# A change to a kernel

A Trainium2 kernel in raw Bass. Each change is traced through the code before it is run; then its result is given, and at the end why.

## The inputs

From the reference program:

~~~python
D_MODEL = 1024
BATCH = 1
SEQ = 512
DEPTH = 1
DEC_BATCH = 1
DEC_SEQ = 1024
PAST_LEN = 128
HEAD_DIM = 64
N_HEADS = D_MODEL // HEAD_DIM
A_HEADS = N_HEADS // 2
A_KV_HEADS = 2
A_GROUP = A_HEADS // A_KV_HEADS
A_RADIUS = 128
B_HEADS = N_HEADS - A_HEADS
B_DILATIONS = ((128, 1), (512, 4), (2048, 16))
A_WIDTH = A_HEADS * HEAD_DIM
A_KV_WIDTH = A_KV_HEADS * HEAD_DIM
B_WIDTH = B_HEADS * HEAD_DIM
MIX_WIDTH = A_WIDTH + B_WIDTH
IN_WIDTH = A_WIDTH + 2 * A_KV_WIDTH + 3 * B_WIDTH
N_EXPERTS = 16
N_GROUPS = 4
EXPERTS_PER_GROUP = N_EXPERTS // N_GROUPS
TOP_K = 2
D_EXPERT = 256
D_SHARED = 256
DEEPNORM_ALPHA = (2 * DEPTH) ** 0.25
DEEPNORM_BETA = (8 * DEPTH) ** -0.25
LN_EPS = 1e-5
RMS_EPS = 1e-6
kernel_name = "hybrid_bidir_window_dilated_moe_encoder"
_drawn_inputs = setup_inputs
def setup_inputs(seed: int = 0) -> dict:
    key = jax.random.key(seed)
    ks = jax.random.split(key, 22)
    nrm = jax.random.normal
    f32 = jnp.float32
    col_scale = jnp.concatenate([
        jnp.ones((A_WIDTH + A_KV_WIDTH,), f32),
        jnp.full((A_KV_WIDTH,), DEEPNORM_BETA, f32),
        jnp.ones((2 * B_WIDTH,), f32),
        jnp.full((B_WIDTH,), DEEPNORM_BETA, f32)])
    return {
        "x_prompt": nrm(ks[0], (BATCH, SEQ, D_MODEL), f32),
        "x_sample": nrm(ks[1], (DEC_BATCH, DEC_SEQ, D_MODEL), f32),
        "w_in": nrm(ks[2], (DEPTH, D_MODEL, IN_WIDTH), f32) * D_MODEL ** -0.5 * col_scale,
        "sink_a": nrm(ks[3], (DEPTH, A_HEADS), f32),
        "norm_a": 1.0 + 0.02 * nrm(ks[4], (DEPTH, A_WIDTH), f32),
        "norm_b": 1.0 + 0.02 * nrm(ks[5], (DEPTH, B_WIDTH), f32),
        "w_out": nrm(ks[6], (DEPTH, MIX_WIDTH, D_MODEL), f32) * MIX_WIDTH ** -0.5 * DEEPNORM_BETA,
        "ln1_g": 1.0 + 0.02 * nrm(ks[7], (DEPTH, D_MODEL), f32),
        "ln1_b": 0.02 * nrm(ks[8], (DEPTH, D_MODEL), f32),
        "w_router": nrm(ks[9], (D_MODEL, N_EXPERTS), f32) * D_MODEL ** -0.5,
        "router_bias": 0.01 * nrm(ks[10], (N_EXPERTS,), f32),
        "w_gate": nrm(ks[11], (DEPTH, N_EXPERTS, D_MODEL, D_EXPERT), f32) * D_MODEL ** -0.5,
        "w_up": nrm(ks[12], (DEPTH, N_EXPERTS, D_MODEL, D_EXPERT), f32) * D_MODEL ** -0.5,
        "w_down": nrm(ks[13], (DEPTH, N_EXPERTS, D_EXPERT, D_MODEL), f32) * D_EXPERT ** -0.5 * DEEPNORM_BETA,
        "ws_gate": nrm(ks[14], (DEPTH, D_MODEL, D_SHARED), f32) * D_MODEL ** -0.5,
        "ws_up": nrm(ks[15], (DEPTH, D_MODEL, D_SHARED), f32) * D_MODEL ** -0.5,
        "ws_down": nrm(ks[16], (DEPTH, D_SHARED, D_MODEL), f32) * D_SHARED ** -0.5 * DEEPNORM_BETA,
        "ln2_g": 1.0 + 0.02 * nrm(ks[17], (DEPTH, D_MODEL), f32),
        "ln2_b": 0.02 * nrm(ks[18], (DEPTH, D_MODEL), f32),
    }
def setup_inputs(seed=0):
    import zlib
    import numpy as np
    out = dict(_drawn_inputs(seed))
    spreads = {}
    factors = {}
    for name, (base, spread) in spreads.items():
        noise = np.random.default_rng([zlib.crc32(name.encode()), seed]).standard_normal(out[name].shape)
        drawn = base * np.exp(spread * noise) if base else spread * noise
        out[name] = __import__('jax').numpy.asarray(drawn.astype(out[name].dtype))
    for name, factor in factors.items():
        out[name] = (out[name] * factor).astype(out[name].dtype)
    return out
~~~

## The kernel

This version passes the check below. Parts that the changes do not touch are left out, as marked.

~~~python
import numpy as np
import concourse.bass as bass
from concourse import mybir
from contextlib import ExitStack
FP32 = mybir.dt.float32
FP32R = mybir.dt.float32r
I32 = mybir.dt.int32
U32 = mybir.dt.uint32
ALU = mybir.AluOpType
ACT = mybir.ActivationFunctionType
AX = mybir.AxisListType
P = 128
D = 1024
KD = D // P
SEQS = ((0, 512), (512, 1024))
TOKENS = 1536
TILES = TOKENS // P
HD = 64
PAIRS = 4
OW = HD + 2
NE = 16
NGRP = 4
DE = 256
# ... lines 24 to 33 left out
SLOT_TILES = (2 * TOKENS + NE * (RT - 1)) // RT // 2 * 2 + 2
# ... lines 35 to 37 left out
COLS = SLOT_TILES * 2
THIRD = 2 * TILES // 3
# ... lines 40 to 42 left out
GT = 512
# ... lines 44 to 57 stand in the diff
    slopes = np.exp2(-8.0 * h / 16).astype(np.float32)
    p = np.arange(P)[:, None]
    hd8 = np.float32(8.0)
    def table(step, ok, slope, mult=None):
# ... lines 62 to 75 left out
    row = np.zeros((P, 512), np.float32)
# ... lines 77 to 84 left out
def encoder_layer(nc, x, w_in, sink, norm_a, norm_b, w_out, ln1_g, ln1_b, w_router, router_bias,
                  w_gate, w_up, w_down, ws_gate, ws_up, ws_down, ln2_g, ln2_b,
                  tab_a, tab_1, tab_2, const, out):
    vb_d = nc.dram_tensor("vb_scratch", (TOKENS, 512), FP32, kind="Internal").ap()
    vb1_d = nc.dram_tensor("vb1_scratch", (TOKENS, 512), FP32, kind="Internal").ap()
# ... lines 90 to 95 stand in the diff
            return ctx.enter_context(nc.sbuf_tensor(name, list(shape), I32))
        def cut(tensor):
            at = [0]
            def take(*dims):
                n = int(np.prod(dims))
                v = tensor[:, at[0]:at[0] + n]
                at[0] += n
                assert at[0] <= tensor.shape[1], (tensor.name, at[0])
                if len(dims) == 2:
                    v = v.rearrange("p (a b) -> p a b", b=dims[1])
                if len(dims) == 3:
                    v = v.rearrange("p (a b c) -> p a b c", b=dims[1], c=dims[2])
                return v
            def move(word):
                at[0] = word
            return take, move
        keep = ctx.enter_context(nc.sbuf_tensor("keep", [P, 1089], FP32))
        take, _ = cut(keep)
# ... lines 114 to 121 left out
        gains = take(KD)
# ... lines 123 to 137 left out
        def split_pair(stack, name, words):
            return [stack.enter_context(nc.sbuf_tensor(name + part, [P, words], FP32R))
                    for part in ("_hi", "_lo")]
        def whole(t, w):
# ... lines 142 to 148 stand in the diff
            with ExitStack() as part:
                Q4_t = part.enter_context(nc.sbuf_tensor("Q4", [P, 2 * GT], FP32R))
# ... lines 151 to 156 left out
            with ExitStack() as part:
                wv_hi, wv_lo = split_pair(part, "w_v", KD * 640)
                a_work = part.enter_context(nc.sbuf_tensor("a_work", [P, 3 * D + KD * 640], FP32))
                take, _ = cut(a_work)
# ... lines 161 to 166 stand in the diff
            tB_t = phase.enter_context(nc.sbuf_tensor("tB", [P, 2 * 256 + 2 * 384], FP32))
            Q0_t = phase.enter_context(nc.sbuf_tensor("Q0", [P, 4 * GT], FP32R))
            KB_t = phase.enter_context(nc.sbuf_tensor("KB", [P, 2 * TOKENS], FP32R))
            Q1_t = phase.enter_context(nc.sbuf_tensor("Q1", [P, 4 * GT], FP32R))
            KA, KB = (t[:].rearrange("p (h n) -> p h n", h=2) for t in (KA_t, KB_t))
# ... lines 172 to 176 left out
            b_work = phase.enter_context(nc.sbuf_tensor("b_work", [P, 7088], FP32))
# ... lines 178 to 181 left out
            probT = take(2, 384)
# ... lines 183 to 205 stand in the diff
            mR = take(2, 8)
# ... lines 207 to 241 stand in the diff
            cmp_ = take(TILES, NE)
# ... lines 243 to 264 left out
            spare = take(COLS)
            steps = take(STEPS)
# ... lines 267 to 281 stand in the diff
        zjunk = take(D)
# ... lines 283 to 287 left out
        bank = [ctx.enter_context(nc.psum_tensor(f"bank{b}", [P, 512], FP32)) for b in range(8)]
# ... lines 289 to 295 stand in the diff
            lg_made lg_ready lgexp_done
# ... lines 297 to 301 left out
        S = {n: ctx.enter_context(nc.semaphore(n)) for n in names}
# ... lines 303 to 347 left out
        BLOCKS = [(0, g) for g in range(3)] + [(k, g) for g in range(3) for k in (1, 2)]
# ... lines 349 to 361 left out
        HEAD = [(0, 0, 8, 0, 4), (2, 0, 3, 5, 7), (1, 0, 8, 8, 12), (2, 3, 8, 13, 18)]
        PLAN = proj_plan(HEAD + [(3, 0, 8, 19, 23), (4, 0, 8, 24, 29), (5, 0, 8, 31, 40), (6, 0, 8, 41, 51), (7, 0, 8, 52, 61),
                                 (8, 0, 8, 62, 71)])
        PLAN_LAST = proj_plan(HEAD + [(3, 0, 8, 19, 22), (4, 0, 8, 23, 28), (5, 0, 8, 30, 46)])
# ... lines 366 to 389 left out
        def _(sp):
# ... lines 391 to 447 left out
            def dup(n, what, g, slot, keys):
                wait("proj_ready", n + 1)
                cols = slice(GT * g, GT * g + GT)
                for half in range(2):
                    rows = slice(HD * half, HD * half + HD)
                    for part in range(2):
# ... lines 454 to 457 left out
                        else:
# ... lines 459 to 464 stand in the diff
                sp.dma_start(rbias, router_bias.partition_broadcast(P)).then_inc(S["wr_loaded"], 16)
                for c in range(2):
                    sp.dma_start(nsink[:, c:8:2], sink[4 * c:4 * c + 4].partition_broadcast(P),
                                 allow_slow_non_contiguous=True).then_inc(S["wr_loaded"], 16)
# ... lines 469 to 489 stand in the diff
            sp.dma_start(tA, tab_a[0]).then_inc(S["ta_loaded"], 16)
# ... lines 491 to 509 left out
            def pair(i, last):
# ... lines 511 to 522 left out
                wait("qk_made", i * UNITS + 16)
# ... lines 524 to 534 stand in the diff
                    sp.dma_start(tA, tab_a[i + 1]).then_inc(S["ta_loaded"], 16)
                dup_pair(3, i)
# ... lines 537 to 550 stand in the diff
# ... lines 551 to 554 left out
# ... lines 555 to 567 stand in the diff
                store_o(7, i)
                if not last:
# ... lines 570 to 572 left out
# ... lines 573 to 581 stand in the diff
                store_o(8, i)
            od_ld, xr_ld = (S["od_ld0"], S["od_ld1"]), (S["xr_ld0"], S["xr_ld1"])
            for i in range(PAIRS):
# ... lines 585 to 591 stand in the diff
                    sp.dma_start(raw_gu[:, k, f], w.rearrange("(k p) f -> p k f", p=P)[:, k, :])\
                      .then_inc(S["wg_ld1" if half else "wg_ld0"], 16)
            def load_raw_d(w):
                sp.dma_start(raw_d, w.rearrange("(k p) n -> p k n", p=P)).then_inc(S["wd_ld"], 16)
            def c_step(t, s, ok):
                if ok(2) and not (isinstance(t, int) and t < 2):
# ... lines 598 to 617 stand in the diff
# ... lines 618 to 620 left out
            for q in range(EARLY):
                for h in range(2):
# ... lines 623 to 633 stand in the diff
# ... lines 634 to 638 left out
            sp.wait_ge(S["wg_lo"], KD)
# ... lines 640 to 684 left out
        def _(pe):
# ... lines 686 to 690 left out
            def three(o, w_hi, w_lo, x_hi, x_lo, first, last):
                nc.tensor.matmul(o, w_hi, x_hi, start=first, stop=False)
                nc.tensor.matmul(o, w_hi, x_lo, start=False, stop=False)
                return nc.tensor.matmul(o, w_lo, x_hi, start=False, stop=last)
# ... lines 695 to 786 left out
            def proj_steps(g, i, last):
                for n, k in (PLAN_LAST if last else PLAN).get(g, []):
                    if k == 0:
                        pe.wait_ge(S["proj_ready"], GROUPS * i + (PRE + (1 if n == 1 else 0 if n == 2 else n - 1)))
                        if n in (1, 6, 7):
                            pe.wait_ge(S["wq_lo"], i * 6 + (8, 10, 12)[(1, 6, 7).index(n)])
                    what, group, slot = PROJ[n]
# ... lines 794 to 829 stand in the diff
# ... lines 830 to 877 left out
            def rt(t, first=False):
# ... lines 879 to 881 left out
                for k in range(KD):
                    last = nc.tensor.matmul(bank[4][:, 0:NE], x1T[:, k, :], w_rt[:, k, :],
# ... lines 884 to 905 stand in the diff
                    c_step(2 * i + 4 + s, s, lambda d: True, 4)
# ... lines 907 to 1026 left out
        def _(act):
# ... lines 1028 to 1049 left out
            def w_split(n, w):
                act.wait_ge(S["wraw_ld"], n * 32 + 32)
# ... lines 1052 to 1057 stand in the diff
                act.wait_ge(S[f"wv_ld{k}"], 32)
                copy(wv_hi[:, 640 * k:640 * k + 640], raw_v[:, k, :]).then_inc(S["wv_hi"], 1)
            for t in range(TILES):
# ... lines 1061 to 1063 left out
                if t == 4:
# ... lines 1065 to 1070 stand in the diff
            for n in range(PRE - 1):
                if n in (1, 2, 3):
                    act.wait_ge(S["dup_done"], 64 * n)
                if n == 4:
                    act.wait_ge(S["dup_q"], 128)
# ... lines 1076 to 1092 left out
            def results(q, i):
# ... lines 1094 to 1107 stand in the diff
                    if g == (0 if i else 2):
                        act.wait_ge(S["dup_done"], 64 * (i * 3 + (4 if i else 3)))
                        act.wait_ge(S["dup_q"], 128 * (i * 6 + (1 if i else 2)))
# ... lines 1111 to 1115 left out
                    if g in splits(last):
                        m = splits(last)[g]
# ... lines 1118 to 1133 stand in the diff
            def merge_exp(t):
                act.wait_ge(S["merge_need"], t + 1)
                nc.scalar.activation(mD, mD, ACT.Exp).then_inc(S["merge_exp"], 1)
            def squares(t, s, junk=bank[7][:]):
                act.wait_ge(S["merged"], t + 1)
# ... lines 1139 to 1153 left out
            def high(dst, at, step, banks, sem, rows=P):
                view = dst[:].rearrange("p (k c) -> p k c", c=step)[:, at // step:at // step + KD,
# ... lines 1156 to 1164 stand in the diff
            def x1t(t, banks=bank[2:4]):
                act.wait_ge(S["x1T_made"], t + 1)
                two_banks(x1T, banks, S["x1T_ready"])
            def store_x1(t, s):
                act.wait_ge(S["x1_ready"], t + 1)
                act.dma_start(x1_t[t], x1s[:, s, :]).then_inc(S["x1_st1" if s else "x1_st0"], 16)
            def xg_high(q, half, n, banks=bank[2:4]):
                act.wait_ge(S["xgT_made"], 2 * q + half + 1)
# ... lines 1173 to 1186 stand in the diff
                if ok(-1) and ok(0):
                    store_x1(t - 1, 1 - s)
            def gu_high(n_k, k, w):
                nc.scalar.activation(w[0][:, bass.ds(k * 512, 512)], raw_gu.rearrange("p k f -> p (k f)")
                                     [:, bass.ds(k * 512, 512)], ACT.Copy).then_inc(S["wg_hi"], 1)
            x1_t = x1_d.rearrange("(t p) d -> t p d", p=P)
            exps(0, 0, False)
            exps(1, 0, False)
# ... lines 1195 to 1207 stand in the diff
                    c_step(2 * i + 4 + s, s, lambda d: True)
# ... lines 1209 to 1331 left out
        def _(dve):
# ... lines 1333 to 1351 left out
            def proj_low(n, b, mod4):
# ... lines 1353 to 1355 left out
                V.tensor_tensor(lo, sums, plain(hi), ALU.subtract).then_inc(S["proj_ready"], 1)
            xt(0)
            xt(1)
            for k in range(KD):
# ... lines 1360 to 1370 stand in the diff
                    w_split(2, w_k)
            def bias(u, i, last):
                kind, half, q_hi, q_lo, k, n, tab, v = kinds[u]
                if u in (0, 24, 32):
                    dve.wait_ge(S[("ta_loaded", "t1_loaded", "t2_loaded")[kind]], i * 16 + 16)
# ... lines 1376 to 1383 left out
            def pT(u, i):
# ... lines 1385 to 1388 left out
                else:
                    for c, (r, _) in enumerate(v):
# ... lines 1391 to 1401 stand in the diff
                    if (at := unit_at(g + 2, i, last)) is not None:
# ... lines 1403 to 1407 left out
                    for n in range(LAST_GROUPS if last else GROUPS - 1):
                        if end[n] == g - 1:
                            proj_low(GROUPS * i + (PRE + n), (PROJ_BANK_LAST if last else PROJ_BANK)[n], PROJ[n][0] == "k")
# ... lines 1411 to 1420 stand in the diff
                                dve.wait_ge(S["wr_loaded"], 64)
# ... lines 1422 to 1429 left out
            def low(dst, hi, at, step, banks, sem, rows=P):
                dv, hv = (a[:].rearrange("p (k c) -> p k c", c=step)[:, at // step:at // step + KD,
                                                                   at % step:at % step + rows]
                          for a in (dst, hi))
                for c in range(2):
                    last = V.tensor_tensor(dv[:, 4 * c:4 * c + 4, :],
# ... lines 1436 to 1444 stand in the diff
                dve.wait_ge(xr_ld[s], n)
                for c in range(2):
                    last = V.scalar_tensor_tensor(res[:, 512 * c:512 * c + 512], xr[:, s, 512 * c:512 * c + 512],
                                                  ALPHA, banks[c][:], ALU.mult, ALU.add)
                last.then_inc(S["res_done"], 1)
            def ln1_stats(t, s):
                dve.drain()
                for c in range(2):
                    V.bn_stats(bst[:, c, :], res[:, 512 * c:512 * c + 512])
                dve.drain()
                V.bn_aggr(mv[:, s, :], bst.rearrange("p a b -> p (a b)")).then_inc(S["ln_var"], 1)
            def ln1_apply(t, s, n):
                dve.wait_ge(S["ln_rstd"], t + 1)
                if n is not None:
                    dve.wait_ge(x1_st[s], n)
                    dve.wait_ge(S["x1T_made"], t - 1)
                V.scalar_tensor_tensor(res, res, mv[:, s, 0:1], ln1g, ALU.subtract, ALU.mult)
                dve.drain()
                V.scalar_tensor_tensor(x1s[:, s, :], res, rstd[:, s, :], ln1b, ALU.mult, ALU.add)\
                 .then_inc(S["x1_ready"], 1)
# ... lines 1465 to 1487 left out
            def merge_rows(t, s, parts=(0, 1, 2)):
# ... lines 1489 to 1495 left out
                if 2 in parts:
# ... lines 1497 to 1499 left out
                    V.tensor_tensor(om_of(t, s)[:, 512:1024], om_of(t, s)[:, 512:1024], junk2, ALU.add).then_inc(S["merged"], 1)
            def xg_low(q, half, n, banks=bank[2:4]):
                dve.wait_ge(S["xg_hi"], 2 * q + half + 1)
                hi, lo = xg_of(n)
# ... lines 1504 to 1519 stand in the diff
                    ln1_stats(t - 1, 1 - s)
                    ln1_apply(t - 1, 1 - s, None if isinstance(t, int) and t < 3 else (m + s - 1) * 16)
            bias(0, 0, False)
            bias(1, 0, False)
# ... lines 1524 to 1530 stand in the diff
                    c_step(2 * i + 4 + s, s, i + 2, lambda d: True)
# ... lines 1532 to 1801 left out
        def _(pool):
# ... lines 1803 to 1807 left out
            def c_step(t, s, ok, k=None):
                if ok(2):
                    pool.wait_ge(S["squares"], t + 3)
                    rsqrt(rms[:, s, :], ssq[:, s, :], eps_rms).then_inc(S["rms_rstd"], 1)
                if ok(-1):
                    pool.wait_ge(S["ln_var"], t)
                    rsqrt(rstd[:, 1 - s, :], mv[:, 1 - s, 1:2], eps_ln).then_inc(S["ln_rstd"], 1)
                if k is not None:
                    pool.wait_ge(S["wg_hi"], k + 1)
                    w = bass.ds(k * 512, 512)
                    G.tensor_tensor(gu1[1][:, w], raw_gu.rearrange("p k f -> p (k f)")[:, w],
                                    plain(gu1[0][:, w]), ALU.subtract).then_inc(S["wg_lo"], 1)
# ... lines 1820 to 1831 left out
                    end.then_inc(S["q_placed"], 1)
# ... lines 1833 to 1841 stand in the diff
                    c_step(2 * i + 4 + s, s, lambda d: True, 2 * i + 2 + s)
# ... lines 1843 to 1929 left out
~~~

## The check

Each version is built for the chip and then run in the instruction-level simulator with its race detector on. The run must end, and the outputs must be finite and agree with the reference within bounds. A version can fail by a data race, a semaphore race, a deadlock, NaN or inf, wrong values, a read of memory that it has not written, or a refusal by the build. The simulator fills memory that was never written with NaN and refuses most reads of bytes that still belong to an earlier tile.

## Change 1, to the kernel above

~~~diff
--- before.py
+++ after.py
@@ -44,14 +44,16 @@
 PRE = 6
 GROUPS = 9
 LAST_GROUPS = 6
-WO_UNITS = (36, 37, 38, 39, 40, 41, 42, 43, 50, 51, 52, 53, 54, 55, 56, 57)
-MERGES = (46, 57, 62)
-OT_UNIT = 55
-OP_UNIT = 58
-OP_UNITS = 14
-WARM = range(35, 55)
-WARM_BANK = 6
-OT0 = 10752
+WO_LOADS = (14, 16, 18, 20, 31, 33, 35, 37)
+MERGES = (46, 51, 56, 61)
+SQUARES = (51, 56, 61, 66)
+SCALED = (53, 58, 67, 70)
+OT_UNITS = (55, 67)
+OP_PLAN = {58 + n // 2: tuple((0, m) for m in (n, n + 1)) for n in range(0, 16, 2)}
+OP_PLAN.update({69 + n // 2: tuple((1, m) for m in (n, n + 1)) for n in range(0, 6, 2)})
+OP_REST = 6
+RES_UNIT = 66
+EARLY_OP = 2
 BIG = 3.0e38
 def constants():
     h = np.arange(1, 17, dtype=np.float32)
@@ -90,6 +92,7 @@
     o_d = nc.dram_tensor("o_scratch", (TOKENS, 3 * PAIRS * 2 * OW), FP32, kind="Internal").ap()
     x1_d = nc.dram_tensor("x1_scratch", (TOKENS, D), FP32, kind="Internal").ap()
     acc_d = nc.dram_tensor("acc_scratch", (TOKENS + 2 * P, D), FP32, kind="Internal").ap()
+    wo_d = nc.dram_tensor("wo_scratch", (P, 2 * KD * D), FP32, kind="Internal").ap()
     ctx = ExitStack()
     with ctx:
         def isb(name, *shape):
@@ -142,7 +145,7 @@
             return t[:].rearrange("p (k c) -> p k c", c=w)
         def plain(a):
             return a.bitcast(FP32)
-        RAW = 2 * D + KD * D
+        GU = KD * 2 * DE
         with ExitStack() as phase:
             xT_t = phase.enter_context(nc.sbuf_tensor("xT", [P, 2 * KD * TOKENS], FP32R))
             xT = xT_t[:].rearrange("p (g s k n) -> p g s k n", g=3, s=2, k=KD)
@@ -161,6 +164,10 @@
                 xin = take(2, D)
                 vst = take(2, 512)
                 raw_v = take(KD, 640)
+                take, move = cut(a_work)
+                move(3 * D)
+                wo_raw = [take(D) for _ in range(2)]
+                wo_s = [take(D) for _ in range(2)]
             KA_t = phase.enter_context(nc.sbuf_tensor("KA", [P, 2 * TOKENS], FP32R))
             tA_t = phase.enter_context(nc.sbuf_tensor("tA", [P, 2 * 384], FP32))
             stage = split_pair(phase, "stage", GT)
@@ -183,23 +190,19 @@
             ost = [take(4, 2, OW) for _ in range(3)]
             zeros = take(256)
         with ExitStack() as phase:
-            raw_o_t = phase.enter_context(nc.sbuf_tensor("raw_o", [P, KD * D], FP32))
-            raw_o = raw_o_t[:].rearrange("p (k n) -> p k n", n=D)
             w_o_t = phase.enter_context(nc.sbuf_tensor("w_o", [P, 2 * KD * D], FP32R))
             w_o = w_o_t[:].rearrange("p (k s n) -> p k s n", s=2, n=D)
-            ln1_t = phase.enter_context(nc.sbuf_tensor("ln1", [P, 2 * D], FP32))
-            ln1g, ln1b = ln1_t[:, 0:D], ln1_t[:, D:2 * D]
-            with ExitStack() as part:
-                part.enter_context(nc.sbuf_tensor("oT0_space", [P, OT0], FP32))
-                oT0_hi, oT0_lo = split_pair(part, "oT0", D)
-            c_work = phase.enter_context(nc.sbuf_tensor("c_work", [P, 12288], FP32))
-            take, _ = cut(c_work)
+            oT_hi, oT_lo = split_pair(phase, "oT", 2 * D)
+            xr_t = phase.enter_context(nc.sbuf_tensor("xr", [P, 2 * D], FP32))
+            xr = xr_t[:].rearrange("p (s n) -> p s n", s=2)
+            phase.enter_context(nc.sbuf_tensor("raw_d_space", [P, 2 * D], FP32))
+            phase.enter_context(nc.sbuf_tensor("Q4_space", [P, 2 * GT], FP32))
+            c_work = phase.enter_context(nc.sbuf_tensor("c_work", [P, 13824], FP32))
+            take, move = cut(c_work)
             x1s = take(2, D)
             res = take(D)
             x1T_flat = take(D)
             x1T = x1T_flat.rearrange("p (k c) -> p k c", c=P)
-            odt, om = [take(3 * PAIRS * 2 * OW)], [take(D)]
-            junk2 = take(512)
             mD = take(4, 8)
             mM = take(2, 8)
             mL = take(3, 8)
@@ -207,35 +210,40 @@
             mW = take(3, 8)
             ssq = take(2, 2)
             rms = take(2, 2)
-            odt.append(take(3 * PAIRS * 2 * OW))
-            xr = take(2, D)
-            om.append(take(D))
             bst = take(2, 6)
             mv = take(2, 2)
             rstd = take(2, 1)
-            oT_hi, oT_lo = split_pair(phase, "oT", 2 * D)
+            odt, om = [take(3 * PAIRS * 2 * OW)], [take(D)]
+            junk2 = take(512)
+            odt.append(take(3 * PAIRS * 2 * OW))
+            move(9472)
+            om.append(take(D))
+            move(11776)
+            ln1g, ln1b = take(D), take(D)
             def om_of(t, s):
                 return x1T_flat if isinstance(t, int) and t == 1 else om[s]
-        GU = KD * 2 * DE
         with ExitStack() as phase:
-            phase.enter_context(nc.sbuf_tensor("xg2_space", [P, RAW + 8 * D], FP32))
+            phase.enter_context(nc.sbuf_tensor("xg2_space", [P, 8 * D], FP32))
             xg2 = split_pair(phase, "xgT2", KD * 2 * P)
-        d_work = ctx.enter_context(nc.sbuf_tensor("d_work", [P, RAW + TILES * D], FP32))
+        d_work = ctx.enter_context(nc.sbuf_tensor("d_work", [P, (TILES + 4) * D], FP32))
         take, _ = cut(d_work)
-        slab = take(2, D)
-        raw_gu = take(KD, 2 * DE)
-        raw_d = take(2, D)
+        base = take(TILES, D)
+        xg = take(2, D)
         sg = take(2, 512)
         hx = take(2, 512)
-        base = take(TILES, D)
+        h_hi, h_lo = split_pair(ctx, "hT", 2 * 512)
+        slab = ctx.enter_context(nc.sbuf_tensor("slab", [P, 2, D], FP32))
+        wd_hi = ctx.enter_context(nc.sbuf_tensor("w_dn_hi", [P, 2 * D], FP32R))
+        raw_d_t = ctx.enter_context(nc.sbuf_tensor("raw_d", [P, 2 * D], FP32))
+        raw_d = raw_d_t[:].rearrange("p (k n) -> p k n", n=D)
         with ExitStack() as phase:
-            r_work = phase.enter_context(nc.sbuf_tensor(
-                "r_work", [P, 2 * GU - 2 * THIRD * (P + 3 * COLS) - 2 * TILES], FP32))
             oneA_t = phase.enter_context(nc.sbuf_tensor("oneA", [P, 2 * THIRD * P], FP32R))
             oneB_t = phase.enter_context(nc.sbuf_tensor("oneB", [P, 2 * THIRD * 3 * COLS], FP32R))
             gate_t = phase.enter_context(nc.sbuf_tensor("gate_hi", [P, 2 * TILES], FP32R))
             oneA = oneA_t[:].rearrange("p (b c a) -> p b c a", b=2, a=P)
             oneB = oneB_t[:].rearrange("p (b c v s) -> p b c v s", b=2, v=3, s=COLS)
+            r_work = phase.enter_context(nc.sbuf_tensor(
+                "r_work", [P, 2 * GU - 2 * THIRD * (P + 3 * COLS) - 2 * TILES], FP32))
             take, _ = cut(r_work)
             score = take(TILES, NE)
             rank = take(TILES, NE)
@@ -267,15 +275,16 @@
             free_row = cmp_.rearrange("p t e -> p (t e)")[:, 0:COLS]
         gu0 = split_pair(ctx, "w_gu0", GU)
         xg1 = split_pair(ctx, "xgT", KD * 2 * P)
-        wd_hi, wd_lo = split_pair(ctx, "w_dn", 2 * D)
-        h_hi, h_lo = split_pair(ctx, "hT", 2 * 512)
-        xg = ctx.enter_context(nc.sbuf_tensor("xg", [P, 2, D], FP32))
+        wd_lo = ctx.enter_context(nc.sbuf_tensor("w_dn_lo", [P, 2 * D], FP32R))
+        ctx.enter_context(nc.sbuf_tensor("spare", [P, 512], FP32))
+        raw_gu_t = ctx.enter_context(nc.sbuf_tensor("raw_gu", [P, GU], FP32))
+        raw_gu = raw_gu_t[:].rearrange("p (k f) -> p k f", f=2 * DE)
+        rows0 = raw_gu_t[:, 0:2 * D].rearrange("p (h d) -> p h d", d=D)
         with ExitStack() as phase:
             xg3 = split_pair(phase, "xgT3", KD * 2 * P)
         gu1 = split_pair(ctx, "w_gu1", GU)
         w_gu = (gu0, gu1)
-        take, move = cut(d_work)
-        move(2048)
+        take, _ = cut(raw_gu_t)
         ln2g = take(D)
         ln2b = take(D)
         zb = take(D)
@@ -289,7 +298,7 @@
         names = """id_loaded c_loaded x_ld0 x_ld1 xt_made xts_ready
             v_made v_ready vb_st0 vb_st1 proj_made proj_hi proj_ready dup_done dup_q ta_loaded t1_loaded t2_loaded
             v1_loaded v2_loaded qk_made biased exp_done pT_made pT_ready pv_made o_ready q_placed steps_begun steps_late zeros_ready y_zeroed
-            o_st0 o_st1 o_st2 wo_loaded wo_rest wr_loaded ln1_loaded
+            o_st0 o_st1 o_st2 gains_ld wo_ld0 wo_ld1 wo_st wo_back0 wo_back1 wr_loaded ln1_loaded
             wv_ld0 wv_ld1 wv_ld2 wv_ld3 wv_ld4 wv_ld5 wv_ld6 wv_ld7 wv_hi wv_made xs_hi wraw_ld wq_hi wq_lo wo_hi wo_lo
             od_ld0 od_ld1 xr_ld0 xr_ld1 x1_st0 x1_st1 op_made res_done oT_made oT_hi oT_lo om_ready
             merge_need merge_exp merged squares rms_rstd ln_var ln_rstd x1_ready x1T_made x1T_ready
@@ -459,6 +468,20 @@
                             for other in range(2):
                                 sp.dma_start(plain(Q[slot][HD * other:HD * other + HD, half, part, :]), src)\
                                   .then_inc(S["dup_q"], 16)
+            def load_wo(k):
+                if k == 0:
+                    sp.wait_ge(S["wv_made"], KD)
+                if k > 1:
+                    sp.wait_ge(S["wo_lo"], 2 * k - 2)
+                for c in range(2):
+                    row = 256 * c + HD * k if k < 4 else P * k + HD * c
+                    sp.dma_start(wo_raw[k % 2][HD * c:HD * c + HD, :], w_out[row:row + HD])\
+                      .then_inc(S["wo_ld1" if k % 2 else "wo_ld0"], 16)
+            def store_wo(k):
+                sp.wait_ge(S["wo_lo"], 2 * k + 2)
+                for part in range(2):
+                    sp.dma_start(wo_d[:, (2 * k + part) * D:(2 * k + part + 1) * D], wo_s[part])\
+                      .then_inc(S["wo_st"], 16)
             def load_small():
                 sp.dma_start(cst[:, P:512], const[:, P:512]).then_inc(S["c_loaded"], 16)
                 sp.dma_start(w_rt, w_router.rearrange("(k p) e -> p k e", p=P)).then_inc(S["wr_loaded"], 16)
@@ -469,21 +492,28 @@
                 for c in range(2):
                     sp.dma_start(gains[HD * c:HD * c + HD, 0:4],
                                  norm_a[256 * c:256 * c + 256].rearrange("(i p) -> p i", p=HD),
-                                 allow_slow_non_contiguous=True).then_inc(S["wo_loaded"], 16)
+                                 allow_slow_non_contiguous=True).then_inc(S["gains_ld"], 16)
                 sp.dma_start(gains[:, 4:8], norm_b.rearrange("(k p) -> p k", p=P),
-                             allow_slow_non_contiguous=True).then_inc(S["wo_loaded"], 16)
+                             allow_slow_non_contiguous=True).then_inc(S["gains_ld"], 16)
             load_x(2)
             load_x(3)
             load_w(KA0, KA0 + HD)
             for t in range(4, TILES):
                 store_v(t - 4)
                 load_x(t)
+                if t == 4:
+                    load_small()
+                if t >= 5:
+                    load_wo(t - 5)
                 if t == 8:
                     load_qa(0, 1)
-                if t == 9:
-                    load_small()
+                if t >= 8:
+                    store_wo(t - 8)
             for t in range(TILES - 4, TILES):
                 store_v(t)
+                if t == TILES - 4:
+                    load_wo(KD - 1)
+                store_wo(t - 4)
             load_kb(0, 2)
             for s in range(2):
                 sp.wait_ge(vb_st[s], 48 * (TILES // 2) + 16)
@@ -524,11 +554,6 @@
                 dup_pair(1, i)
                 store_o(1, i)
                 dup_pair(2, i)
-                if last:
-                    sp.wait_ge(S["proj_made"], PRE + GROUPS * i + 2)
-                    for c, part in enumerate((w_out[0:256], w_out[256:512])):
-                        sp.dma_start(raw_o[HD * c:HD * c + HD, 0:4, :],
-                                     part.rearrange("(i p) n -> p i n", p=HD)).then_inc(S["wo_loaded"], 16)
                 store_o(2, i)
                 if not last:
                     wait("biased", i * UNITS + 24)
@@ -537,14 +562,15 @@
                 wait("qk_made", i * UNITS + 24)
                 if last:
                     dup_pair(4, i)
-                    sp.dma_start(raw_o[:, 4:8, :], w_out[512:1024].rearrange("(k p) n -> p k n", p=P))\
-                      .then_inc(S["wo_rest"], 16)
                     store_o(3, i)
                     store_o(4, i)
                     sp.wait_ge(o_st[0], 16 * 11 + 16)
                     sp.wait_ge(o_st[1], 16 * 11 + 16)
-                    sp.dma_start(odt[0], od_t[0]).then_inc(od_ld[0], 16)
+                    for t in range(2):
+                        sp.dma_start(odt[t], od_t[t]).then_inc(od_ld[t], 16)
                     dup_pair(5, i)
+                    for t in range(2):
+                        sp.dma_start(xr[:, t, :], x_t[t]).then_inc(xr_ld[t], 16)
                 else:
                     dup_pair(4, i)
                     store_o(3, i)
@@ -555,13 +581,14 @@
                     store_o(4, i)
                 store_o(5, i)
                 if last:
-                    sp.wait_ge(S["dup_q"], 128 * 6 * PAIRS)
-                    sp.dma_start(odt[1], od_t[1]).then_inc(od_ld[1], 16)
                     sp.wait_ge(S["merged"], 1)
                     sp.dma_start(odt[0], od_t[2]).then_inc(od_ld[0], 16)
                 if not last:
                     dup_pair(6, i)
                 store_o(6, i)
+                if last:
+                    sp.wait_ge(S["merged"], 2)
+                    sp.dma_start(odt[1], od_t[3]).then_inc(od_ld[1], 16)
                 if not last:
                     wait("qk_made", i * UNITS + 56)
                     dup_pair(7, i)
@@ -573,9 +600,6 @@
                     sp.dma_start(t1, tab_1[i + 1]).then_inc(S["t1_loaded"], 16)
                     sp.dma_start(t2, tab_2[i + 1]).then_inc(S["t2_loaded"], 16)
                 if last:
-                    sp.wait_ge(S["merged"], 2)
-                    sp.dma_start(odt[1], od_t[3]).then_inc(od_ld[1], 16)
-                if last:
                     wait("qk_made", i * UNITS + 68)
                     sp.dma_start(ln1g, ln1_g.partition_broadcast(P)).then_inc(S["ln1_loaded"], 16)
                     sp.dma_start(ln1b, ln1_b.partition_broadcast(P)).then_inc(S["ln1_loaded"], 16)
@@ -585,7 +609,6 @@
                 pair(i, i == PAIRS - 1)
             wait("o_ready", 18 * PAIRS)
             sp.wait_ge(S["pT_ready"], UNITS * PAIRS)
-            sp.dma_start(xr[:, 0, :], x_t[0]).then_inc(xr_ld[0], 16)
             def load_raw_gu(gate_w, up_w, half):
                 k = slice(KD // 2 * half, KD // 2 * half + KD // 2)
                 for w, f in ((gate_w, slice(0, DE)), (up_w, slice(DE, 2 * DE))):
@@ -598,20 +621,14 @@
                     sp.wait_ge(S["merged"], t + 1)
                     sp.dma_start(odt[s], od_t[t + 2]).then_inc(od_ld[s], 16)
                 if ok(1):
-                    if not isinstance(t, int) or t > 0:
-                        sp.wait_ge(S["res_done"], t)
-                    else:
-                        sp.wait_ge(S["op_made"], 1)
+                    sp.wait_ge(S["res_done"], t)
                     sp.dma_start(xr[:, 1 - s, :], x_t[t + 1]).then_inc(xr_ld[1 - s], 16)
-            for t in range(2):
-                c_step(t, t, lambda d: True)
-                if t == 0:
-                    sp.wait_ge(S["wo_lo"], 2 * KD)
-                    for c in range(3):
-                        sp.wait_ge(o_st[c], 16 * 3 * PAIRS + 16)
-                    for half in range(2):
-                        load_raw_gu(ws_gate, ws_up, half)
-                    load_raw_d(ws_down)
+            for c in range(3):
+                sp.wait_ge(o_st[c], 16 * 3 * PAIRS + 16)
+            for half in range(2):
+                load_raw_gu(ws_gate, ws_up, half)
+            load_raw_d(ws_down)
+            c_step(1, 1, lambda d: True)
             with sp.Fori(0, TILES // 2 - 2) as i:
                 for s in range(2):
                     c_step(2 * i + 2 + s, s, lambda d: True)
@@ -623,11 +640,13 @@
                     sp.wait_ge(S[f"x1_st{h}"], 16 * (q + 1))
                 if q == 1:
                     sp.wait_ge(S["op_made"], TILES)
-                    sp.dma_start(xg[:], x1_two[q]).then_inc(S["rows1_ld"], 16)
+                    sp.dma_start(xg, x1_two[q]).then_inc(S["rows1_ld"], 16)
                     continue
                 if q > 1:
                     sp.wait_ge(S["xgT_made"], 2)
-                sp.dma_start(slab, x1_two[q]).then_inc(S["rows_ld"], 16)
+                if q == 0:
+                    sp.wait_ge(S["wg_lo"], KD)
+                sp.dma_start(slab[:] if q else rows0, x1_two[q]).then_inc(S["rows_ld"], 16)
             for q in range(EARLY):
                 sp.dma_start(base[:, 2 * q:2 * q + 2, :], x1_two[q]).then_inc(S["base_ld"], 16)
             for h in range(2):
@@ -794,36 +813,33 @@
                     proj(w_q if what == "q" else w_k, group, k, (PROJ_BANK_LAST if last else PROJ_BANK)[n])
             def ot(t, s, banks=bank[5:7]):
                 pe.wait_ge(S["om_ready"], t + 1)
-                if t > 2:
+                if isinstance(t, int) and t == 1:
+                    pe.wait_ge(S["res_done"], 1)
+                if not isinstance(t, int) or t > 3:
                     pe.wait_ge(S["oT_lo"], t)
                 transposes(om_of(t, s), banks, S["oT_made"])
-            def op_first(n):
+            def op_early(t, n):
                 k, c = n % KD, n // KD
                 if n == 0:
-                    pe.wait_ge(S["oT_lo"], 1)
-                if c == 0:
-                    pe.wait_ge(S["wo_lo"], 2 * k + 2)
-                last = three(bank[6 + c][:], oT0_hi[:, k * P:k * P + P], oT0_lo[:, k * P:k * P + P],
+                    pe.wait_ge(S["oT_lo"], t + 1)
+                if t == 0 and n in (0, 4):
+                    pe.wait_ge(S["wo_back1" if n else "wo_back0"], 64)
+                a = t * D + k * P
+                last = three(bank[6 + c][:], oT_hi[:, a:a + P], oT_lo[:, a:a + P],
                              w_o[:, k, 0, 512 * c:512 * c + 512], w_o[:, k, 1, 512 * c:512 * c + 512],
                              k == 0, k == KD - 1)
                 if n == 2 * KD - 1:
                     last.then_inc(S["op_made"], 1)
-            def warm(i, count):
-                pe.wait_ge(S["proj_ready"], GROUPS * i + PRE + 5)
-                for c in range(count):
-                    nc.tensor.matmul(bank[WARM_BANK][:], KB[:, 0, 0:P], KB[:, c, 0:GT], start=True, stop=True)
             def pair(i, last):
                 for g in range(UNITS):
                     if (at := unit_at(g + 2, i, last)) is not None:
                         qk(*at)
                     proj_steps(g, i, last)
-                    if last and g in WARM:
-                        warm(i, 1 if PLAN_LAST.get(g) else 2)
-                    if last and g == OT_UNIT:
+                    if last and g in OT_UNITS:
                         pe.wait_ge(S["proj_ready"], PRE + GROUPS * i + LAST_GROUPS)
-                        ot(0, 0, bank[6:8])
-                    if last and OP_UNIT <= g < OP_UNIT + OP_UNITS:
-                        op_first(g - OP_UNIT)
+                        ot(OT_UNITS.index(g), OT_UNITS.index(g), bank[6:8])
+                    for t, n in OP_PLAN.get(g, ()) if last else ():
+                        op_early(t, n)
                     if (at := unit_at(g + 1, i, last)) is not None:
                         pT(*at)
                     pv(g, i)
@@ -884,22 +900,25 @@
                                             start=k == 0, stop=k == KD - 1)
                 last.then_inc(S["lg_made"], 1)
             def c_step(t, s, ok, n):
-                op(t, s, n == 1, (lambda: dxt(slab, 1, 0, 0)) if n == TILES - 1 else None)
+                op(t, s, n == EARLY_OP, (lambda: dxt(rows0, 1, 0, 0)) if n == TILES - 1 else None)
                 if ok(-2):
+                    if n == EARLY_OP:
+                        pe.wait_ge(S["oT_lo"], 4)
                     x1t(t - 2, s, n == 2)
                 if ok(2):
-                    if n == 1:
-                        pe.wait_ge(S["res_done"], 1)
+                    if n == EARLY_OP:
+                        pe.wait_ge(S["res_done"], 2)
                     ot(t + 2, s)
                 if n == TILES - 2:
-                    dxt(slab, 0, 0, 0)
+                    dxt(rows0, 0, 0, 0)
                 if ok(-3):
                     rt(t - 3, n == 3)
-            ot(1, 1, bank[2:4])
-            for n in range(OP_UNITS, 2 * KD):
-                op_first(n)
-            ot(2, 0, bank[4:6])
-            for t in range(1, 4):
+            for n in range(OP_REST, 2 * KD):
+                if n == 3 * KD // 2:
+                    ot(2, 0, bank[4:6])
+                    ot(3, 1, bank[2:4])
+                op_early(1, n)
+            for t in range(EARLY_OP, 4):
                 c_step(t, t % 2, lambda d, t=t: 0 <= t + d < TILES, t)
             with pe.Fori(0, TILES // 2 - 3) as i:
                 for s in range(2):
@@ -1052,6 +1071,16 @@
                 for c in range(2):
                     copy(w[0][:, 512 * c:512 * c + 512], raw_w_t[:, 512 * c:512 * c + 512])\
                       .then_inc(S["wq_hi"], 1)
+            def wo_high(k):
+                if k == 0:
+                    act.wait_ge(S["gains_ld"], 48)
+                act.wait_ge(S["wo_ld1" if k % 2 else "wo_ld0"], 32 * (k // 2) + 32)
+                if k > 0:
+                    act.wait_ge(S["wo_st"], 32 * k)
+                for c in range(2):
+                    w = slice(512 * c, 512 * c + 512)
+                    nc.scalar.activation(wo_s[0][:, w].bitcast(FP32R), wo_raw[k % 2][:, w], ACT.Copy,
+                                         scale=gains[:, k:k + 1]).then_inc(S["wo_hi"], 1)
             xt(0)
             xt(1)
             for k in range(KD):
@@ -1065,6 +1094,8 @@
                     w_split(0, w_k)
                 if t == 9:
                     w_split(1, w_q)
+                if t >= 4:
+                    wo_high(t - 4)
             def proj_high(n, b, mod4):
                 act.wait_ge(S["proj_made"], n + 1)
                 copy(*by_place(stage[0][:], bank[b][:], mod4)).then_inc(S["proj_hi"], 1)
@@ -1094,14 +1125,11 @@
                 act.wait_ge(S["pv_made"], i * 18 + q + 1)
                 copy(ost[q // 2 % 3][:, :, q % 2, 0:HD],
                      bank[4 + q % 2][:, 0:4 * HD].rearrange("p (t e) -> p t e", e=HD)).then_inc(S["o_ready"], 1)
-            def wo_high(n):
-                k, w = n // 2, slice(512 * (n % 2), 512 * (n % 2) + 512)
-                if n == 0:
-                    act.wait_ge(S["wo_loaded"], 80)
-                if n == KD:
-                    act.wait_ge(S["wo_rest"], 16)
-                nc.scalar.activation(w_o[:, k, 0, w], raw_o[:, k, w], ACT.Copy, scale=gains[:, k:k + 1])\
-                  .then_inc(S["wo_hi"], 1)
+            def wo_back(k):
+                if k == 0:
+                    act.wait_ge(S["wo_st"], 32 * KD)
+                at = slice(2 * k * D, 2 * k * D + 2 * D)
+                act.dma_start(plain(w_o_t[:, at]), wo_d[:, at]).then_inc(S["wo_back1" if k >= 4 else "wo_back0"], 16)
             def pair(i, last):
                 end = group_end(PLAN_LAST if last else PLAN)
                 for g in range(UNITS):
@@ -1118,16 +1146,17 @@
                         w_split(3 * i + (3 + m), (w_q, w_k, w_q)[m])
                     if (at := unit_at(g + 2, i, last)) is not None:
                         exps(*at)
-                    if last and g in WO_UNITS:
-                        wo_high(WO_UNITS.index(g))
-                    if last and g == OT_UNIT + 1:
-                        oT_high(0, 0, bank[6:8], oT0_hi)
+                    if last and g in WO_LOADS:
+                        wo_back(WO_LOADS.index(g))
+                    if last and g - 1 in OT_UNITS:
+                        t = OT_UNITS.index(g - 1)
+                        oT_high(t, t, bank[6:8])
                     for t, m in enumerate(MERGES if last else ()):
                         if g == m + 1:
                             merge_exp(t)
-                        if g == m + 5:
+                        if g == SQUARES[t]:
                             squares(t, t % 2, x1s[:, 1, 0:512])
-                        if g == m + 7:
+                        if g == SCALED[t]:
                             scaled(t, t % 2)
                     if g % 4 == 3:
                         results(g // 4, i)
@@ -1156,9 +1185,9 @@
                                                                   at % step:at % step + rows]
                 copy(view[:, 0:4, :], banks[0][:].rearrange("p (k c) -> p k c", c=P)[:, :, 0:rows])
                 copy(view[:, 4:8, :], banks[1][:].rearrange("p (k c) -> p k c", c=P)[:, :, 0:rows]).then_inc(sem, 1)
-            def oT_high(t, s, banks=bank[5:7], hi=oT_hi):
+            def oT_high(t, s, banks=bank[5:7]):
                 act.wait_ge(S["oT_made"], t + 1)
-                high(hi, s * D, P, banks, S["oT_hi"])
+                high(oT_hi, s * D, P, banks, S["oT_hi"])
             def lg(t):
                 act.wait_ge(S["lg_made"], t + 1)
                 copy(logits[:, t, :], bank[4][:, 0:NE]).then_inc(S["lg_ready"], 1)
@@ -1173,14 +1202,14 @@
                 high(xg_of(n)[0], half * P, 2 * P, banks, S["xg_hi"], half_rows(n, half))
             def c_step(t, s, ok, n=4):
                 if ok(1):
-                    oT_high(t + 1, 1 - s, bank[2:4] if n == 0 else bank[4:6] if n == 1 else bank[5:7])
-                if ok(2) and n > 0:
+                    oT_high(t + 1, 1 - s, bank[2:4] if n == EARLY_OP else bank[5:7])
+                if ok(2):
                     merge_exp(t + 2)
                 if ok(-4):
                     lg(t - 4)
                 if ok(-3):
                     x1t(t - 3)
-                if ok(2) and n > 0:
+                if ok(2):
                     norm(t + 2, s)
                 if n == TILES - 1:
                     xg_high(0, 0, 0, bank[5:7])
@@ -1195,13 +1224,13 @@
             for i in range(PAIRS):
                 pair(i, i == PAIRS - 1)
             act.wait_ge(S["o_ready"], 18 * PAIRS)
-            for t in range(2):
-                c_step(t, t % 2, lambda d, t=t: 0 <= t + d < TILES, t)
+            oT_high(2, 0, bank[4:6])
+            store_x1(0, 0)
             act.wait_ge(S["wg_ld0"], 32)
             act.wait_ge(S["wg_ld1"], 32)
             act.wait_ge(S["y_zeroed"], 32)
-            for t in range(2, 4):
-                c_step(t, t % 2, lambda d, t=t: 0 <= t + d < TILES)
+            for t in range(EARLY_OP, 4):
+                c_step(t, t % 2, lambda d, t=t: 0 <= t + d < TILES, t)
                 gu_high(0, t - 2, gu1)
             with act.Fori(0, TILES // 2 - 3) as i:
                 for s in range(2):
@@ -1360,11 +1389,20 @@
                 dve.wait_ge(S["wv_hi"], k + 1)
                 V.tensor_tensor(wv_lo[:, 640 * k:640 * k + 640], raw_v[:, k, :],
                                 plain(wv_hi[:, 640 * k:640 * k + 640]), ALU.subtract).then_inc(S["wv_made"], 1)
+            def wo_low(k):
+                for c in range(2):
+                    w = slice(512 * c, 512 * c + 512)
+                    dve.wait_ge(S["wo_hi"], 2 * k + c + 1)
+                    V.scalar_tensor_tensor(wo_s[1][:, w].bitcast(FP32R), wo_raw[k % 2][:, w], gains[:, k:k + 1],
+                                           wo_s[0][:, w], ALU.mult, ALU.subtract).then_inc(S["wo_lo"], 1)
             for t in range(2, TILES):
                 xt(t)
                 if t == 6:
                     w_split(0, w_k)
+                if t >= 5:
+                    wo_low(t - 5)
             w_split(1, w_q)
+            wo_low(KD - 1)
             for n in range(PRE - 1):
                 proj_low(n, FIRST_BANK[n], False)
                 if n == 2:
@@ -1391,11 +1429,6 @@
                         last = V.tensor_copy(probT[0:r, u % 2, P * c:P * c + P],
                                              bank[2 + u % 2][0:r, P * c:P * c + P])
                 last.then_inc(S["pT_ready"], 1)
-            def wo_low(n):
-                k, w = n // 2, slice(512 * (n % 2), 512 * (n % 2) + 512)
-                dve.wait_ge(S["wo_hi"], n + 1)
-                V.scalar_tensor_tensor(w_o[:, k, 1, w], raw_o[:, k, w], gains[:, k:k + 1],
-                                       plain(w_o[:, k, 0, w]), ALU.mult, ALU.subtract).then_inc(S["wo_lo"], 1)
             def pair(i, last):
                 end = group_end(PLAN_LAST if last else PLAN)
                 for g in range(UNITS):
@@ -1411,10 +1444,13 @@
                     if g in splits(last):
                         m = splits(last)[g]
                         w_split(3 * i + (3 + m), (w_q, w_k, w_q)[m])
-                    if last and g in WO_UNITS:
-                        wo_low(WO_UNITS.index(g))
-                    if last and g == OT_UNIT + 1:
-                        oT_low(0, 0, bank[6:8], oT0_hi, oT0_lo)
+                    if last and g - 1 in OT_UNITS:
+                        t = OT_UNITS.index(g - 1)
+                        oT_low(t, t, bank[6:8])
+                    if last and g == RES_UNIT:
+                        residual(0, 0, 16, bank[6:8])
+                    if last and g == RES_UNIT + 1:
+                        ln1_stats(0, 0)
                     for t, m in enumerate(MERGES if last else ()):
                         if g == m:
                             if t == 0:
@@ -1436,9 +1472,9 @@
                                            banks[c][:].rearrange("p (k c) -> p k c", c=P)[:, :, 0:rows],
                                            plain(hv[:, 4 * c:4 * c + 4, :]), ALU.subtract)
                 last.then_inc(sem, 1)
-            def oT_low(t, s, banks=bank[5:7], hi=oT_hi, lo=oT_lo):
+            def oT_low(t, s, banks=bank[5:7]):
                 dve.wait_ge(S["oT_hi"], t + 1)
-                low(lo, hi, s * D, P, banks, S["oT_lo"])
+                low(oT_lo, oT_hi, s * D, P, banks, S["oT_lo"])
             def residual(t, s, n, banks=bank[0:2]):
                 dve.drain()
                 dve.wait_ge(S["op_made"], t + 1)
@@ -1504,16 +1540,14 @@
                 low(lo, hi, half * P, 2 * P, banks, S["xg_lo"], half_rows(n, half))
             def c_step(t, s, m, ok, n=4):
                 if ok(-1):
-                    residual(t - 1, 1 - s, (m + s) * 16, bank[6:8] if n == 1 else bank[0:2])
-                if ok(2) and n > 0:
+                    residual(t - 1, 1 - s, (m + s) * 16, bank[6:8] if n == EARLY_OP else bank[0:2])
+                if ok(2):
                     merge_max(t + 2, s, m * 16 + 32)
                 if ok(1):
-                    oT_low(t + 1, 1 - s, bank[2:4] if n == 0 else bank[4:6] if n == 1 else bank[5:7])
-                if ok(2) and n > 0:
+                    oT_low(t + 1, 1 - s, bank[2:4] if n == EARLY_OP else bank[5:7])
+                if ok(2):
                     merge_factors(t + 2, s)
                     merge_rows(t + 2, s)
-                if n == 0:
-                    dve.wait_ge(S["ln1_loaded"], 32)
                 if n == TILES - 1:
                     xg_low(0, 0, 0, bank[5:7])
                 if ok(-1):
@@ -1524,7 +1558,10 @@
             pT(0, 0)
             for i in range(PAIRS):
                 pair(i, i == PAIRS - 1)
-            for t in range(4):
+            oT_low(2, 0, bank[4:6])
+            dve.wait_ge(S["ln1_loaded"], 32)
+            ln1_apply(0, 0, None)
+            for t in range(EARLY_OP, 4):
                 c_step(t, t % 2, t // 2, lambda d, t=t: 0 <= t + d < TILES, t)
             with dve.Fori(0, TILES // 2 - 3) as i:
                 for s in range(2):
@@ -1833,9 +1870,10 @@
             for i in range(PAIRS):
                 for g in range(3):
                     if i == PAIRS - 1 and g == 2:
-                        c_step(-2, 0, lambda d: d == 2)
+                        for t in (-2, -1):
+                            c_step(t, t % 2, lambda d: d == 2)
                     place_queries(i, g, i == PAIRS - 1)
-            for t in range(-1, 4):
+            for t in range(4):
                 c_step(t, t % 2, lambda d, t=t: 0 <= t + d < TILES, t - 2 if t >= 2 else None)
             with pool.Fori(0, TILES // 2 - 3) as i:
                 for s in range(2):
~~~

### Trace

1. Hunks in order.
 - Constants: `WO_UNITS`, `WARM`, `OT0` and the other old ones go; `WO_LOADS`, `OT_UNITS=(55,67)`, `OP_PLAN`, `OP_REST=6`, `EARLY_OP=2` arrive.
 - DRAM: `wo_d` is added.
 - SBUF: `wo_raw`, `wo_s` are cut over `raw_v`. `raw_o` and `oT0` go. `oT_hi/lo` and `xr` sit behind `w_o`. `c_work` is re-cut. `slab`, `raw_gu`, `raw_d`, `xg` move, and `rows0` is new.
 - Semaphores: `gains_ld wo_ld0/1 wo_st wo_back0/1`.
 - SP: `load_wo`, `store_wo`; `odt[1]` and `xr` are loaded early; `c_step(0)` goes.
 - PE: `op_first` becomes `op_early(t, n)` on banks 6 and 7, `warm` goes, and the tail order changes.
 - ACT: `wo_high` is early, `wo_back` is new, and the tail has `oT_high(2)`, `store_x1(0)`.
 - DVE: `wo_low` is early; `residual(0)` at 66, stats at 67, and a new tail.
 - Pool: `c_step(-1)` moves before the last `place_queries`.

2. The early weight split. Is `wo_raw` free when loaded? `load_wo(0)` waits `wv_made >= 8`, and `raw_v` starts at 2048+1024 = `3 * D`, so the last `raw_v` reads are behind it. For k=2 the wait is `wo_lo >= 2`, both halves of k=0; for k=7 it is 12, both halves of k=5. `wo_s` is rewritten by ACT only after `wo_st >= 32 * k`, and each store waits `wo_lo >= 2k+2`. DVE writes `wo_s[1]` behind `wo_hi`, which is behind the same `wo_st`. Reuse is ordered.

3. Does the split cycle? ACT `wo_high(6)` at t=10 needs `wo_st` 192, from `store_wo(5)` in the SP tail at t=9. That store needs `wo_lo` 12, made by DVE at t=10 after `xt(10)`. The V work in ACT's loop is left out, but SP's `store_v` at that point concerns tile 9, behind ACT's t=10. No cycle appears in the printed lines.

4. Bringing it back. `wo_back(0)` waits `wo_st >= 32 * KD` = 256 = 8 x 32. Four transfers of 16 go to each of `wo_back0/1`, and PE waits 64 on each before k=0 and k=4. Only the full total is used, as the Trainium skill's page "DMA: Bandwidth & Descriptors" requires. The target k 0..3 is words 0..8191, the first group of `xT`, at units 14 to 20. The removed load of `raw_o` into that group waited for projections 0 and 1, and `PLAN_LAST` ends projection 1 at unit 12. k 4..7 is the second group from unit 31, after projection 4 ends at 28. ACT's `proj_high` holds the wait on `proj_made`; its call is left out.

5. `c_work` offsets: x1s 0, res 2048, x1T 3072, small arrays 4096 to 4234, odt[0] to 5818, om[0] to 6842, junk2 to 7354, odt[1] to 8938, om[1] 9472 to 10496, ln1 11776 to 13824. The end equals the declared size. What lies beneath depends on lines 151 to 156, which are left out; no clash can be shown there.

6. `xr` lies over `xT` group 2. SP loads it after `dup_pair(5, i)`, which by `wait("proj_ready", n + 1)` follows the last projection. Its counts: xr0 gets tile 0 (16), then tile 2 (32) from `c_step(1, 1)` after `res_done >= 1`. `residual(1)` takes (1+0)*16=16 on xr1 and `residual(2)` takes (1+1)*16=32 on xr0. They agree. `od_ld` is 32 on each side after tiles 2 and 3, and `merge_max(4)` asks 48, loaded by `c_step(2)`. Closed.

7. Banks 6 and 7. Tile 0: transposes at unit 55, products at 58 to 65, `residual(0)` at DVE unit 66. PE's `ot(1)` at 67 has `pe.wait_ge(S["res_done"], 1)` and overwrites them after the read. `op_early(1, 0)` at 69 waits `oT_lo >= 2`, so both readers of the transposes are done. In the tail, `ot(2)` uses banks 4:6 and `ot(3)` banks 2:4, while tile 1 stays in 6 and 7. `ot(4)` writes banks 5 and 6 after `res_done >= 2`. The PE also waits `oT_lo >= 4` before `x1t(0)`. The banks hold.

8. `oT_hi` slots. The old code had `oT0_hi` apart; now `a = t * D + k * P` puts tile 1 in slot 1, words 1024 to 2047. PE tail: `for n in range(OP_REST, 2 * KD): if n == 3 * KD // 2:` runs `ot(2, 0, ...)` and `ot(3, 1, ...)` at n=12, then `op_early(1, n)` for n=12, 13, 14, 15. These have k = 4..7, c = 1, and read `oT_hi[:, 1536:2048]` through `three`. `oT_made` reaches 4 at the end of `ot(3)`, ahead of those twelve matmuls.

9. Who writes slot 1 next, and behind what? ACT's `c_step(2, 0, ..., 2)` begins with `oT_high(3, 1, bank[2:4])`. It waits only `oT_made >= 4`, and `high(oT_hi, s * D, ...)` with s=1 copies over k 0..3 and then k 4..7 of slot 1. The second copy covers exactly the words in step 8.

10. Does something earlier on ACT order it after `op_early(1, 15)`, that is after `op_made >= 2`?
 - `oT_high(2)`: `oT_made >= 3`.
 - `store_x1(0, 0)`: `x1_ready >= 1`, from `ln1_apply(0)`, which follows `oT_low(2)`, `ln1_loaded` and `ln_rstd >= 1`. The last comes from Pool on `ln_var >= 1`, set at DVE unit 67. None needs `op_made` 2.
 - `wg_ld0/1 >= 32`: SP loads behind `o_st`.
 - `y_zeroed`: its producer is left out, but a zeroing has no printed link to this product.

 DVE's `residual(1, ...)` waits `op_made >= 2`, yet it stands in DVE's `c_step(2)` and nothing ACT awaits before this copy comes after it. `ot` guards `oT_lo` only for t > 3, so `ot(3)` adds no order. The oT_lo half is different: `oT_low(3)` follows `residual(1)` on DVE and is safe.

11. Does the same hazard hit slot 0? `oT_high(2)` waits `oT_made >= 3`, issued after all `op_early(0)` products, and the Trainium skill's TensorE page says matmuls complete in program order. Slot 0 closes. For slot 1 that rule works the other way: the matmuls n=12..15 come after the one that signals.

12. Pool. `c_step(-1)` waits `squares >= 2`, given at ACT unit 56, before `place_queries(3, 2)`. Could PE need that placement before unit 56 and hang? Its consumers are left out, so no cycle is established. `scaled(1)` at 58 needs the new order or a prompt placement, which is consistent.

13. Weighing. The split, the reload, the counts and the banks close. `oT_hi` slot 1 does not: the ACT copy of tile 3 and the PE's last four products of tile 1 touch the same words with no wait between them. It is unordered on every schedule, so the race detector should report it even if ACT arrives late. If timing were unlucky, tile 1's values would be wrong as well. A Pool hang would come earlier, but it rests on lines left out. The forecast is a data race on `oT_hi`.

Verdict before the run: it fails with a data race (chance of passing: 5 in 100).

### Result

The version deadlocked.

~~~text
DeadlockException: Deadlock detected!
simulate(): machine quiescent with 56 timeline(s) still parked — deadlock:
  core 0 I-12128: parked on SemWait { wait: SyncWait { sync_type: semaphore, id: 120, ant_name: Some("qk_made"), wait_mode: sem_ge_imm, wait_value: Some(28), wait_reg: None }, receive_overhead_ns: 8 }
  core 0 I-124: parked on SemWait { wait: SyncWait { sync_type: semaphore, id: 158, ant_name: Some("wo_lo"), wait_mode: sem_ge_imm, wait_value: Some(4), wait_reg: None }, receive_overhead_ns: 0 }
  core 0 I-1427: parked on SemWait { wait: SyncWait { sync_type: semaphore, id: 105, ant_name: Some("xts_ready"), wait_mode: sem_ge_imm, wait_value: Some(8), wait_reg: None }, receive_overhead_ns: 29 }
~~~

## Trying a fix

Of 56 parked timelines the cut message prints three. `wo_lo` 4 fits SP's `load_wo(3)` at t=8: `2 * k - 2`. It needs `wo_low(1)`, hence `wo_high(1)`, which waits `wo_st` 32. Only `store_wo(0)` supplies that, and the change's loop puts it after `load_wo(3)`. The cycle closes; step 3 missed it. The tail repeats it: `load_wo(KD - 1)` needs `wo_lo` 12, hence `store_wo(4)`, issued next. `xts_ready` 8 (likely PE) and `qk_made` 28 (likely Pool) are downstream. `store_wo(k - 3)` must precede `load_wo(k)` in both loops; dropping a wait would race. Steps 8 to 10 separately show `oT_high(3)` unordered with tile 1's last products, so ACT gets an `op_made` wait as well.

~~~diff
--- before.py
+++ after.py
@@ -504,15 +504,15 @@
                 if t == 4:
                     load_small()
+                if t >= 8:
+                    store_wo(t - 8)
                 if t >= 5:
                     load_wo(t - 5)
                 if t == 8:
                     load_qa(0, 1)
-                if t >= 8:
-                    store_wo(t - 8)
             for t in range(TILES - 4, TILES):
                 store_v(t)
+                store_wo(t - 4)
                 if t == TILES - 4:
                     load_wo(KD - 1)
-                store_wo(t - 4)
             load_kb(0, 2)
             for s in range(2):
@@ -1230,4 +1230,5 @@
             act.wait_ge(S["wg_ld1"], 32)
             act.wait_ge(S["y_zeroed"], 32)
+            act.wait_ge(S["op_made"], 2)
             for t in range(EARLY_OP, 4):
                 c_step(t, t % 2, lambda d, t=t: 0 <= t + d < TILES, t)
~~~

Each store now waits only for its own split, and every later load finds the stores it needs already issued, so both SP cycles open. The `op_made` wait puts tile 3's copy behind tile 1's products, whose inputs ACT has finished by then; its count of 2 is reached before PE needs that copy. No space changes. The risk lies in the unprinted guards of banks 2 to 5 and of the space under `c_work`, where another hidden race may show. Chance of passing: 70 in 100.

The patched version passed the check.

The run confirms that the two reordered SP loops end the deadlock, and the check reports no race on `oT_hi`; the patched version was not run on a chip. The `op_made` wait was not tested alone, so its need is not proven by a run. The patch cures the cycle. It gives up the overlap of tile 3's copy with tile 1's last products; issuing `ot(3, 1, bank[2:4])` after that loop is another place.

## Why change 1 failed

The deciding rule comes from the code: a queue held at a wait cannot issue the later instruction that the wait depends on. The cycle uses only semaphores and program order, so a chip would hang too (not run).

Before the change no part of `w_out` was staged and stored: `raw_o` held all of it, and ACT and DVE split it straight into `w_o`, so no load of `w_out` needed a store of its split parts.

For slot 1 of `oT_hi`, a signal from the PE covers only the matmuls issued before it. The earlier `c_step` ran `op(t, ...)` ahead of `ot(t + 2, s)`, so tile 3's signal came after tile 1's products.

The trace in hindsight. Step 3 went wrong. It tested one case, "ACT `wo_high(6)` at t=10 needs `wo_st` 192", and closed with "No cycle appears in the printed lines". It followed the wait of the store but never the wait inside `load_wo`, which stands ahead of that store's predecessors on SP. Step 2 had already quoted both halves, the `wo_lo` wait and the `wo_st` wait, but only to show that reuse was ordered.

Step 13 carried the error on by counting the split among the parts that close, and so forecast a race where the run deadlocked first.

The race on `oT_hi` slot 1 in steps 8 to 10 follows from the printed code, but this run stopped before it. The patched version does not have it, because ACT waits for `op_made` 2 before it copies tile 3; no run showed the race itself.

To carry over. When one queue issues both the loads and the stores of a new buffered pipeline, trace each load's wait back through the other engines to the store that it needs, from the first trip in which the buffers are reused, and check that this store stands earlier on the queue.
